# Token mixer, gated FFN, differential attention and top-two mixture of experts

A Trainium2 kernel in Tile, and a series of changes to it. Each change is traced through the code, then its result is given.

The kernel runs one layer stack over 256 tokens of width 1024: a recurrent mixer, a gated feed-forward block, differential attention and an eight-expert block with top-two routing. The residual `xr` stays in SBUF throughout, and most weights stream in through `wtile`, which loads a `raw` tile by DMA and splits each part into `whi` and `wlo`, so that `mm3` builds a precise product from three matmuls. Pools `raw` and `wp` hold two and three slots per tag, and the expert phase adds six slots in `raw3`. Matmul results gather in PSUM and are read out by ScalarE and VectorE. The framework records reads and writes of every tile, generates all semaphore waits, and hands a slot on only after every access to its former tile.

## The inputs

The reference program's inputs, by name, type and shape:

~~~text
x: float32 [1, 256, 1024]
positions: int32 [1, 256]
e_ln_mix: float32 [1, 1024]
e_w_in: float32 [1, 1024, 2816]
e_conv_w: float32 [1, 4, 512]
e_conv_b: float32 [1, 512]
e_gate_a_w: float32 [1, 8, 64, 64]
e_gate_a_b: float32 [1, 512]
e_gate_x_w: float32 [1, 8, 64, 64]
e_gate_x_b: float32 [1, 512]
e_lru_lambda: float32 [1, 512]
e_shift_mu: float32 [1, 1792]
e_w0: float32 [1, 512]
e_w2: float32 [1, 64, 512]
e_a0: float32 [1, 512]
e_a2: float32 [1, 64, 512]
e_g2: float32 [1, 128, 512]
e_k_k: float32 [1, 512]
e_k_a: float32 [1, 512]
e_r_k: float32 [1, 8, 64]
e_gn_w: float32 [1, 512]
e_gn_b: float32 [1, 512]
e_w_out: float32 [1, 1024, 1024]
e_ln_ffn: float32 [1, 1024]
e_ffn_gate: float32 [1, 1024, 2816]
e_ffn_up: float32 [1, 1024, 2816]
e_ffn_down: float32 [1, 2816, 1024]
o_ln_mix: float32 [1, 1024]
o_w_qkv: float32 [1, 1024, 3072]
o_q_norm: float32 [1, 64]
o_k_norm: float32 [1, 64]
o_lambda_q1: float32 [1, 64]
o_lambda_k1: float32 [1, 64]
o_lambda_q2: float32 [1, 64]
o_lambda_k2: float32 [1, 64]
o_subln: float32 [1, 128]
o_w_o: float32 [1, 1024, 1024]
o_ln_ffn: float32 [1, 1024]
o_router: float32 [1, 1024, 8]
o_moe_gate: float32 [1, 8, 1024, 3584]
o_moe_up: float32 [1, 8, 1024, 3584]
o_moe_down: float32 [1, 8, 3584, 1024]
~~~

## The kernel

This version passes the check below. Parts that the changes do not touch are left out, as marked.

~~~python
import math
from contextlib import ExitStack
import numpy as np
import concourse.bass as bass
import concourse.bacc as bacc
import concourse.tile as tile
from concourse import mybir
from concourse.bass_utils import run_bass_kernel_spmd
F32 = mybir.dt.float32
F32R = mybir.dt.float32r
I32 = mybir.dt.int32
U8 = mybir.dt.uint8
AF = mybir.ActivationFunctionType
ALU = mybir.AluOpType
AX = mybir.AxisListType
PSUM = bass.MemoryType.PSUM
D = 1024
T = 256
NE = 8
FFN = 2816
ED = 3584
LAMBDA_INIT = 0.8 - 0.6 * math.exp(-0.3)
RMS_EPS = 1e-6
GN_EPS = 64e-5
C_DECAY = math.exp(-0.5)
NEG = -1.0e30
CAP = 128
PC = {}
# ... lines 29 to 34 left out
NPC = _n
CF = {"ident": (0, 128), "blk2": (128, 2), "iota8": (130, 8), "freq": (138, 8), "su": (146, 128),
      "ones": (274, 128), "blk": (402, 128), "iota": (530, 128), "caus": (658, 256), "id32": (914, 32)}
NCF = 946
NCF0 = 146
LEVELS = (1, 2, 4, 8, 16)
NCI = 256 + 32 * len(LEVELS)
# ... lines 42 to 45 left out
    def put(name, v):
        a, w = CF[name]
        cf[:, a:a + w] = v
# ... lines 49 to 68 left out
def body(tc, I, out, stop=None):
    nc = tc.nc
    V, S, G, PE = nc.vector, nc.scalar, nc.gpsimd, nc.tensor
    with ExitStack() as ctx:
        def pool(st, name, bufs, **k):
            return st.enter_context(tc.tile_pool(name=name, bufs=bufs, reuse_waits="tile", **k))
        consts = pool(ctx, "consts", 1)
        resid = pool(ctx, "resid", 1)
        raws = [pool(ctx, "raw", 2)] * 2
        nraw = [0]
        xr = resid.tile([128, 2, D], F32, name="x")
        for t in range(2):
            nc.sync.dma_start(xr[:, t, :], I["x"][:, t, :])
        cf = consts.tile([128, NCF], F32, name="cf")
        pc = consts.tile([128, NPC], F32, name="pc")
        ci = consts.tile([128, NCI], U8, name="ci")
        nc.scalar.dma_start(cf[:, :NCF0], I["cf"][:, :NCF0])
        nc.scalar.dma_start(pc, I["pc"])
        def C(name):
            a, w = CF[name]
            return cf[:, a:a + w]
        def P(name, i=None):
            a, w = PC[name]
            return pc[:, a:a + w] if i is None else pc[:, a + i:a + i + 1]
        ident = C("ident")
        def split(hi, lo, src):
            S.activation(hi, src, AF.Copy)
            V.tensor_tensor(lo, src, hi.bitcast(F32), op=ALU.subtract)
        wps = [pool(ctx, "wp", 3)] * 3
        nw = [0]
        late = {}
        def wtile(src, parts, n=2048):
            raw = raws[nraw[0] % len(raws)].tile([128, 2048], F32, name="raw")
            nraw[0] += 1
            nc.sync.dma_start(raw[:, :n], src)
            w = n // parts
            res = []
            for i in range(parts):
                pl = wps[nw[0] % len(wps)]
                nw[0] += 1
                hi = pl.tile([128, w], F32R, name="whi")
                lo = pl.tile([128, w], F32R, name="wlo")
                if late and nw[0] in late:
                    with tc.issue_after(late[nw[0]]):
                        split(hi, lo, raw[:, i * w:(i + 1) * w])
                else:
                    split(hi, lo, raw[:, i * w:(i + 1) * w])
                res.append((hi, lo))
            return res
        def mm(o, l, r, start=True, stop=True):
            PE.matmul(o, l, r, start=start, stop=stop, skip_group_check=True)
        def mm3(o, lh, rh, start, stop):
            mm(o, lh[0], rh[0], start, False)
            mm(o, lh[0], rh[1], False, False)
            mm(o, lh[1], rh[0], False, stop)
        def rsqrt(pl, x, n, name):
            y = pl.tile([128, n], I32, name=name + "y")
            t = pl.tile([128, n], F32, name=name + "t")
            V.tensor_scalar(y, x.bitcast(I32), -0.5, 1597463007.0, op0=ALU.mult, op1=ALU.add)
            yf = y.bitcast(F32)
            for _ in range(3):
                V.tensor_tensor(t, yf, yf, op=ALU.mult)
                V.scalar_tensor_tensor(t, t, -0.5, x, op0=ALU.mult, op1=ALU.mult)
                V.scalar_tensor_tensor(yf, t, 1.5, yf, op0=ALU.add, op1=ALU.mult)
            return yf
        def x_part(hT, ps, tag, h, gain, ks=None):
            for k in (range(4 * h, 4 * h + 4, 2) if ks is None else ks):
                p = ps.tile([128, 2, T], F32, name=tag)
                for a in range(2):
                    for t in range(2):
                        PE.transpose(p[:, a, t * 128:(t + 1) * 128],
                                     xr[:, t, (k + a) * 128:(k + a + 1) * 128], ident)
                for a in range(2):
                    g = P(gain, k + a)
                    hi = hT[0][:, k + a, :]
                    if len(hT) == 1 and a == 1:
                        V.tensor_scalar(hi, p[:, a, :], g, None, op0=ALU.mult)
                        continue
                    S.activation(hi, p[:, a, :], AF.Copy, scale=g)
                    if len(hT) == 2:
                        V.scalar_tensor_tensor(hT[1][:, k + a, :], p[:, a, :], g, hi.bitcast(F32),
                                               op0=ALU.mult, op1=ALU.subtract)
        def sq_part(ss, h, junk):
            for t in range(2):
                S.activation(junk, xr[:, t, h * 512:(h + 1) * 512], AF.Square, accum_out=ss[:, h, t:t + 1])
        def rstd(pl, ss, name):
            V.tensor_tensor(ss[:, 0, :], ss[:, 0, :], ss[:, 1, :], op=ALU.add)
            V.tensor_scalar(ss[:, 0, :], ss[:, 0, :], 1.0 / D, RMS_EPS, op0=ALU.mult, op1=ALU.add)
            return rsqrt(pl, ss[:, 0, :], 2, name)
        def add_half(acc, h):
            w = slice(h * 512, (h + 1) * 512)
            for t in range(2):
                V.tensor_tensor(xr[:, t, w], acc[t], xr[:, t, w], op=ALU.add)
        def tok_steps(acc, aT, ks, wt, start, stop):
            for n, k in enumerate(ks):
                hi, lo = wt[n // 2]
                w = slice((n % 2) * 512, (n % 2 + 1) * 512)
                for t in range(2):
                    tt = slice(t * 128, (t + 1) * 128)
                    mm3(acc[t], (aT[0][:, k, tt], aT[1][:, k, tt]), (hi[:, w], lo[:, w]),
                        start and n == 0, stop and n == len(ks) - 1)
                yield
        def tok_mm(*a):
            run(tok_steps(*a))
        def run(g):
            for _ in g:
                pass
        def seq(*gens):
            for g in gens:
                yield from g
        def together(*gens):
            gens = list(gens)
            while gens:
                gens = [g for g in gens if next(g, g) is not g]
        def dump():
            nc.sync.dma_start(out.rearrange("(t p) d -> p t d", p=128), xr)
        hTp = pool(ctx, "hT", 1)
        def new_hT():
            return (hTp.tile([128, 8, T], F32R, name="hThi"), hTp.tile([128, 8, T], F32R, name="hTlo"))
        ssp = pool(ctx, "ssp", 2)
        with ExitStack() as st:
            one = pool(st, "m_one", 1)
            psw = pool(st, "m_psw", 2, space=PSUM)
            pse = pool(st, "m_pse", 2, space=PSUM)
            psi = [pool(st, f"m_psi{i}", 1, space=PSUM) for i in range(2)]
            psc = pool(st, "m_psc", 2, space=PSUM)
            hT = new_hT()
            with tc.tile_pool(name="m_n", bufs=1) as tp:
                ss = ssp.tile([128, 2, 2], F32, name="ss")
                junk = tp.tile([128, D], F32, name="junk")
                for t in range(2):
                    S.activation(junk, xr[:, t, :], AF.Square, accum_out=ss[:, 0, t:t + 1])
                V.tensor_scalar(ss[:, 0, :], ss[:, 0, :], 1.0 / D, RMS_EPS, op0=ALU.mult, op1=ALU.add)
                rs = rsqrt(ssp, ss[:, 0, :], 2, "rs")
                xn = tp.tile([128, 2, D], F32, name="xn")
                V.tensor_scalar(xn[:, 0, :], xr[:, 0, :], rs[:, 0:1], None, op0=ALU.mult)
                S.activation(xn[:, 1, :], xr[:, 1, :], AF.Copy, scale=rs[:, 1:2])
                for k in range(0, 8, 2):
                    p = pse.tile([128, 2, T], F32, name="pe")
                    for a in range(2):
                        for t in range(2):
                            PE.transpose(p[:, a, t * 128:(t + 1) * 128],
                                         xn[:, t, (k + a) * 128:(k + a + 1) * 128], ident)
                    for a in range(2):
                        g = P("ln0", k + a)
# ... lines 214 to 218 left out
            def load_w(i):
                wq[i] = wtile(I["w_in"][i], 2)
            def proj(i):
                if i // 2 not in wq:
                    load_w(i // 2)
                hi, lo = wq[i // 2][i % 2]
                p = psw.tile([128, T], F32, name="pw")
                for k in range(8):
                    w = slice(k * 128, (k + 1) * 128)
                    mm3(p, (hi[:, w], lo[:, w]), (hT[0][:, k, :], hT[1][:, k, :]), k == 0, k == 7)
                    if k in (2, 5):
                        yield
                yield
                return p
            load_w(0)
            load_w(1)
            lora = one.tile([128, 3, 512], F32, name="lora")
            nc.sync.dma_start(lora, I["lora"])
            nc.sync.dma_start(cf[:, NCF0:], I["cf"][:, NCF0:])
            with tc.tile_pool(name="m_ci", bufs=1) as tp:
                ci32 = tp.tile([128, NCI], I32, name="ci32")
# ... lines 240 to 242 left out
            dp = one.tile([128, 72], F32, name="dp")
            _d = [0]
            def dcol(n):
                a = _d[0]
                _d[0] += n
                return dp[:, a:a + n]
            def affine(name, n, a, b=0.0):
                c = dcol(n)
                V.tensor_scalar(c, P(name), a, b, op0=ALU.mult, op1=ALU.add)
                return c
# ... lines 253 to 278 left out
            zero = one.tile([128, 128], F32, name="zero")
            V.memset(zero, 0.0)
            def shifted(dst, p, i):
                S.activation(dst, p, AF.Copy, scale=omu[:, i:i + 1])
                V.scalar_tensor_tensor(dst[:, 1:], p[:, :T - 1], P("mu", i), dst[:, 1:],
                                       op0=ALU.mult, op1=ALU.add)
# ... lines 285 to 288 left out
            for i in range(4):
                t_ = ab.tile([128, 2, 2, 2, 2, 128], F32, name=f"AB{i}")
                G.memset(t_, 0.0)
                ABs.append(t_)
                t_ = ab.tile([128, 4, 128], F32, name=f"G{i}")
                G.memset(t_, 0.0)
                Gs.append(t_)
            for i in range(2):
                t_ = ab.tile([128, len(LEVELS), 4, 32], F32, name=f"X{i}")
# ... lines 298 to 300 left out
                t_ = ab.tile([64, 4, 64], F32, name=f"R64{i}")
                G.memset(t_, 0.0)
                R64s.append(t_)
            wa = one.tile([128, T], F32, name="wa")
            xg = one.tile([128, T], F32, name="xg")
            def low_rank():
                shifted(wa, (yield from proj(0)), 0)
                S.activation(wa[0:64], wa[0:64], AF.Tanh)
                shifted(xg, (yield from proj(1)), 1)
                S.activation(xg, xg, AF.Tanh, scale=0.5)
                V.tensor_scalar(xg, xg, 0.5, 0.5, op0=ALU.mult, op1=ALU.add)
            gw = one.tile([128, 2, 4, 128], F32, name="gw")
            yT = (one.tile([128, 8, T], F32R, name="yThi"), one.tile([128, 8, T], F32R, name="yTlo"))
            osb = one.tile([128, 2, 8, 64], F32, name="osb")
            mask = ci[:, 0:256][:, None, :].to_broadcast([128, 2, 256])
            st_ = [{} for _ in range(4)]
            def elem(hp):
                d = st_[hp]
                cs = slice(hp * 128, (hp + 1) * 128)
                k0 = wk.tile([128, T], F32, name="k0")
                shifted(k0, (yield from proj(2 + 3 * hp)), 6 + hp)
                r0 = wk.tile([128, T], F32, name="r0")
                shifted(r0, (yield from proj(3 + 3 * hp)), 2 + hp)
                v0 = wk.tile([128, T], F32, name="v0")
                shifted(v0, (yield from proj(4 + 3 * hp)), 10 + hp)
                pd = pse.tile([128, 2, T], F32, name="pe")
                mm(pd[:, 0, :], lora[:, 0, cs], wa)
                mm(pd[:, 1, :], lora[:, 1, cs], wa)
                ta = wk.tile([128, T], F32, name="ta", bufs=1)
                w = wk.tile([128, T], F32, name="tmp")
# ... lines 331 to 334 left out
                Wc = wk.tile([128, 2, 129], F32, name="Wc", bufs=1)
                Wi = wk.tile([128, 2, 128], F32, name="Wi", bufs=1)
                mid = wk.tile([128, 3], F32, name="mid", bufs=4)
# ... lines 338 to 346 left out
                sq = wk.tile([128, T], F32, name="tmp")
                S.activation(sq, k0, AF.Square, scale=P("k_k", hp))
                pn = pse.tile([128, 2, T], F32, name="pe")
# ... lines 350 to 352 left out
                kss = wk.tile([128, 4], F32, name="kss")
                V.tensor_scalar(kss, pn[:, 0, 0:4], 1e-24, None, op0=ALU.max)
                rn = rsqrt(wk, kss, 4, "kn")
                rnb = wk.tile([128, 4, 64], F32, name="rnb", bufs=1)
                S.activation(rnb, rn[:, :, None].to_broadcast([128, 4, 64]), AF.Copy)
                pn = pse.tile([128, 2, T], F32, name="pe")
# ... lines 359 to 361 left out
                kk = wk.tile([128, 2, 128], F32, name="kk", bufs=1)
# ... lines 363 to 365 left out
                ar = wk.tile([128, 2, 2, 128], F32, name="ar", bufs=4)
                V.scalar_tensor_tensor(ar[:, 0], kk, -1.0, Wc[:, :, 0:128], op0=ALU.mult, op1=ALU.mult)
                V.tensor_tensor(ar[:, 1], r0.rearrange("p (a b) -> p a b", a=2), Wc[:, :, 1:], op=ALU.mult)
                bw = wk.tile([128, 2, 128], F32, name="bw")
# ... lines 370 to 372 left out
                tk = wk.tile([128, T], F32, name="tmp")
                S.activation(tk, ta, AF.Identity, scale=kah[:, hp:hp + 1], bias=okah[:, hp:hp + 1])
                V.tensor_tensor(k0, k0, tk, op=ALU.mult)
                kw = wk.tile([128, 2, 128], F32, name="kw")
                V.tensor_tensor(kw, k0.rearrange("p (a b) -> p a b", a=2), Wi, op=ALU.mult)
                yield
                qb = wk.tile([128, T], F32, name="tmp")
                V.scalar_tensor_tensor(qb, r0, P("r_k", hp), k0, op0=ALU.mult, op1=ALU.mult)
                pb = pse.tile([128, 2, T], F32, name="pe")
                mm(pb[:, 0, :], C("blk"), qb)
                b_ = one.tile([128, T], F32, name=f"bon{hp}")
# ... lines 384 to 386 left out
            def ptile(hp):
                return psi[hp % 2].tile([128, 4, 128], F32, name="pi")
            def ctile():
                return psc.tile([128, 4, 128], F32, name="pc")
            def scores(hp):
                d = st_[hp]
                bw, kw, ar, v0 = d["bw"], d["kw"], d["ar"], d["v0"]
                AB = ABs[hp]
# ... lines 395 to 407 left out
                tok = ab.tile([128, 4, 128], F32, name="tok", bufs=4)
# ... lines 409 to 411 left out
            def inverse(hp):
# ... lines 413 to 415 left out
                def blk(i, n=32):
                    return slice(i * n, (i + 1) * n)
                def AT(c, rows, cols):
                    return ABs[hp][rows, 0, c // 2, c % 2, 0, cols]
                def blocks_mm(lhs, rhs):
                    p = ptile(hp)
                    for c in range(4):
                        for i in range(4):
                            mm(p[blk(i), c, 0:32], lhs(c, blk(i)), rhs(c, blk(i)))
                    return p[:, :, 0:32]
                R = None
                for n in range(nl):
                    Xp = blocks_mm(lambda c, b: AT(c, b, b), lambda c, b: id32[b] if n == 0 else R[b, c, :])
                    om = ci[:, 256 + 32 * n:288 + 32 * n][:, None, :].to_broadcast([128, 4, 32])
                    X = Xs[q][:, n]
# ... lines 431 to 434 left out
                    else:
                        Rp = blocks_mm(lambda c, b: Gm[b, c, :], lambda c, b: X[b, c, :])
                        R = wk.tile([128, 4, 32], F32, name=f"R{q}", bufs=1)
                        S.activation(R, Rp, AF.Copy)
                    Gm = wk.tile([128, 4, 32], F32, name=f"Gm{q}", bufs=1)
# ... lines 440 to 449 left out
                X = wk.tile([128, 4, 32], F32, name=f"R{q}", bufs=1)
# ... lines 451 to 466 left out
                X = wk.tile([128, 4, 64], F32, name=f"X64{q}", bufs=1)
# ... lines 468 to 474 left out
            def chain(hp):
                d = st_[hp]
                AB = ABs[hp]
                tok, ar, mid, Gf = d["tok"], d["ar"], d["mid"], Gs[hp]
                Sb = None
                for t in range(2):
# ... lines 481 to 487 left out
                    xs = wk.tile([128, 128], F32, name="xs", bufs=4)
# ... lines 489 to 494 left out
                    sa = wk.tile([128, 128], F32, name="sa", bufs=4)
# ... lines 496 to 498 left out
                    if t == 0:
                        mm(px[:, 2, :], tok[:, 3, :], vt, True, False)
                        mm(px[:, 2, :], tok[:, 2, :], sa, False, True)
                        Sb = wk.tile([128, 128], F32, name="Sb")
# ... lines 503 to 517 left out
            def gnorm(hp):
                o4 = osb[:, :, 2 * hp:2 * hp + 4, :]
                st8 = wk.tile([128, 2, 2, 4], F32, name="gst")
# ... lines 521 to 523 left out
                o2 = wk.tile([128, 2, 4, 64], F32, name="o2", bufs=1)
# ... lines 525 to 531 left out
                pg = pse.tile([128, 2, T], F32, name="pe")
# ... lines 533 to 536 left out
                pu = pse.tile([128, 2, T], F32, name="pe")
                for q in range(2):
                    mm(pu[:, q, :], lora[:, 2, (hp + q) * 128:(hp + q + 1) * 128], xg)
                for q in range(2):
                    hq = hp + q
                    y_ = wk.tile([128, T], F32, name="tmp")
# ... lines 543 to 546 left out
            hv_ = one.tile([128, 4, T], F32, name="hv")
            def lru(j):
                xc = wk.tile([128, T], F32, name="xc", bufs=1)
                tav = wk.tile([128, T], F32, name="tav", bufs=1)
                txv = wk.tile([128, T], F32, name="txv", bufs=1)
                av = wk.tile([128, T], F32, name="av", bufs=1)
# ... lines 553 to 558 left out
                pgt = psw.tile([128, 2, T], F32, name="pw")
# ... lines 560 to 565 left out
                a2 = wk.tile([128, T], F32, name="tmp2")
# ... lines 567 to 574 left out
            def lru_gate(*js):
              for j in js:
                p = yield from proj(18 + j)
                g2 = wk.tile([128, T], F32, name="tmp2")
                S.activation(g2, p, AF.Square)
                V.tensor_scalar(g2, g2, 0.044715, 1.0, op0=ALU.mult, op1=ALU.add)
                V.tensor_tensor(g2, g2, p, op=ALU.mult)
                S.activation(g2, g2, AF.Tanh, scale=math.sqrt(2.0 / math.pi))
                V.scalar_tensor_tensor(g2, g2, 1.0, p, op0=ALU.add, op1=ALU.mult)
                V.scalar_tensor_tensor(g2, g2, 0.5, hv_[:, j, :], op0=ALU.mult, op1=ALU.mult)
                split(yT[0][:, j, :], yT[1][:, j, :], g2)
                yield
            hT1 = new_hT()
            ss1 = ssp.tile([128, 2, 2], F32, name="ss")
            def out_half(kh):
                for h in range(2):
                    acc = [psw.tile([128, 512], F32, name="pw") for _ in range(2)]
                    yield from tok_steps(acc, yT, range(4 * kh, 4 * kh + 4), wtile(I["w_out"][2 * h + kh], 2), True, True)
                    add_half(acc, h)
                    if kh == 1:
                        x_part(hT1, pse, "pe", h, "ln1")
                        sq_part(ss1, h, wk.tile([128, 512], F32, name="o2", bufs=1))
            ch = [chain(hp) for hp in range(4)]
            def head(hp):
                yield from elem(hp)
                yield from scores(hp)
# ... lines 601 to 623 left out
        def tables():
            rows = tabp.tile([128, 5, 64], F32, name="rows")
            nc.scalar.dma_start(rows, I["rows"].broadcast_to([128, 5, 64]))
            posi = tabp.tile([128, 2], I32, name="posi")
            nc.scalar.dma_start(posi, I["pos"])
            posf = tabp.tile([128, 2], F32, name="posf")
            V.tensor_copy(posf, posi)
            ang = tabp.tile([128, 2, 8], F32, name="ang")
            for t in range(2):
                V.tensor_scalar(ang[:, t, :], C("freq"), posf[:, t:t + 1], None, op0=ALU.mult)
            rk = tabp.tile([128, 2, 8], F32, name="rk")
            MAGIC = 12582912.0
# ... lines 636 to 643 left out
            sn = tabp.tile([128, 2, 8], F32, name="sn")
            cn = tabp.tile([128, 2, 8], F32, name="cn")
# ... lines 646 to 649 left out
            tab = tabp.tile([128, 2, 4, 2, 8], F32, name="tab")
# ... lines 651 to 655 left out
            dots = tabp.tile([128, 2], F32, name="dots")
            for n in range(2):
                jk = tabp.tile([128, 64], F32, name="jk")
# ... lines 659 to 661 left out
            nlam = tabp.tile([128, 1], F32, name="nlam")
            V.tensor_tensor(nlam, dots[:, 1:2], dots[:, 0:1], op=ALU.subtract)
            V.tensor_scalar(nlam, nlam, LAMBDA_INIT, None, op0=ALU.subtract)
            subg = tabp.tile([128, 1], F32, name="subg")
            V.tensor_scalar(subg, P("sub"), 1.0 - LAMBDA_INIT, None, op0=ALU.mult)
            gb = tabp.tile([128, D], F32, name="gb")
            nc.scalar.dma_start(gb, I["ln3"].broadcast_to([128, D]))
            rt = tabp.tile([128, 8, NE], F32, name="rt")
# ... lines 670 to 674 left out
        comb = rout.tile([128, 2, NE], F32, name="comb")
        slot = rout.tile([128, 2, NE], F32, name="slot")
        cmax = rout.tile([128, 1], F32, name="cmax")
        cint = rout.tile([128, 1], I32, name="cint")
        m8 = rout.tile([128, 2, 8], F32, name="m8")
        i8 = rout.tile([128, 2, 8], mybir.dt.uint32, name="i8")
        f8 = rout.tile([128, 2, 8], F32, name="f8")
        o12 = rout.tile([128, 2, 2, NE], F32, name="o12")
        sel = rout.tile([128, 2, NE], F32R, name="sel")
        cr = rout.tile([128, 2, 128], F32R, name="cr")
        ge = rout.tile([128, 2, 2], F32, name="ge")
        with ExitStack() as st:
# ... lines 687 to 692 left out
            pr = pst.tile([128, 2, T], F32, name="pt")
            for t in range(2):
                mm(pr[:, 0, t * 128:(t + 1) * 128], rs[:, t:t + 1].to_broadcast([128, 128]), ident)
            rb = one.tile([128, T], F32, name="rb")
            S.activation(rb, pr[:, 0, :], AF.Copy)
            rb2 = rb[:, None, :].to_broadcast([128, 2, T])
            fT = (one.tile([128, 22, T], F32R, name="fThi"), one.tile([128, 22, T], F32R, name="fTlo"))
            def up(src):
                wt = wtile(src, 2)
                p = ps.tile([128, 2, T], F32, name="pu")
                for a in range(2):
                    hi, lo = wt[a]
                    for k in range(8):
                        w = slice(k * 128, (k + 1) * 128)
                        mm3(p[:, a, :], (hi[:, w], lo[:, w]), (hT[0][:, k, :], hT[1][:, k, :]), k == 0, k == 7)
                return p
            def down(acc, h, c):
                if c < 5:
                    wt = wtile(I["f_down"][h, c], 2)
                else:
                    wt = wtile(I["f_dtail"][h], 1, 1024)
                tok_mm(acc, fT, range(4 * c, min(4 * c + 4, 22)), wt, c == 0, c == 5)
            acc = [psa.tile([128, 512], F32, name=f"acc{t}") for t in range(2)]
            for j in range(11):
                pg = up(I["f_gate"][j])
                pu = up(I["f_up"][j])
                g = wk.tile([128, 2, T], F32, name="g")
                u = wk.tile([128, 2, T], F32, name="u")
# ... lines 721 to 730 left out
            ss2 = ssp.tile([128, 2, 2], F32, name="ss")
            for h in range(2):
                if h == 1:
                    acc = [psa.tile([128, 512], F32, name=f"acc{t}") for t in range(2)]
# ... lines 735 to 738 left out
                sq_part(ss2, h, wk.tile([128, 2, T], F32, name="u").rearrange("p a b -> p (a b)"))
        if stop == "ffn":
            return dump()
        with ExitStack() as st:
# ... lines 743 to 749 left out
            rs2 = ssp.tile([128, 2], F32, name="rs2")
            V.tensor_tensor(rs2, rs, rs, op=ALU.mult)
            V.tensor_scalar(rs2, rs2, 1.0 / 64, None, op0=ALU.mult)
            def qkv(j):
                pq = [psq.tile([128, 512], F32, name="pq") for _ in range(2)]
                for h in range(2):
                    tok_mm(pq, hT, range(4 * h, 4 * h + 4), wtile(I["w_qkv"][2 * j + h], 2), h == 0, h == 1)
                return pq
            oT = (one.tile([128, 8, T], F32R, name="oThi"), one.tile([128, 8, T], F32R, name="oTlo"))
            qT = [one.tile([128, 8, T], F32, name=f"qT{i}") for i in range(2)]
            vs = one.tile([128, 2, D], F32, name="vs")
            caus = C("caus")
            def qk_in(hh, d):
                d["ss"] = ss = wk.tile([128, 2, 2, 8], F32, name="qss")
                d["qs"] = qs = wk.tile([128, 2, 2, 8, 64], F32, name="qs")
                for q in range(2):
                    pq = qkv(2 * q + hh)
                    for t in range(2):
                        sq = wk.tile([128, 8, 64], F32, name="qsq")
                        S.activation(qs[:, q, t], pq[t].rearrange("p (g d) -> p g d", d=64), AF.Copy)
                        S.activation(sq, qs[:, q, t], AF.Square)
                        V.tensor_reduce(ss[:, q, t, :], sq, axis=AX.X, op=ALU.add)
            def qk_fin(hh, d):
# ... lines 773 to 779 left out
                for t in range(2):
# ... lines 781 to 783 left out
                    m = wk.tile([128, 4, 2, 8, 8], F32, name="rm", bufs=1)
# ... lines 785 to 789 left out
                    for q in range(2):
                        p = pss.tile([128, 4, 128], F32, name="pt")
# ... lines 792 to 794 left out
                        S.activation(qT[q][:, 4 * hh:4 * hh + 4, t * 128:(t + 1) * 128], p, AF.Copy,
                                     scale=P("qg" if q == 0 else "kg"))
            def v_in(hh):
                pq = qkv(4 + hh)
                for t in range(2):
                    S.activation(vs[:, t, hh * 512:(hh + 1) * 512], pq[t], AF.Copy, scale=rs[:, t:t + 1])
            cols = (slice(0, 128), slice(128, 384))
            aTs = [None] * 8
            def soft(h):
                mx = wk.tile([128, 4], F32, name="mx")
                sm = wk.tile([128, 4], F32, name="sm")
                s = wk.tile([128, 2, 384], F32, name="s")
                ps_ = [pss.tile([128, 384], F32, name="pt") for _ in range(2)]
# ... lines 808 to 811 left out
                for c in range(2):
                    for t in range(2):
                        V.tensor_tensor_reduce(out=s[:, c, cols[t]], in0=ps_[c][:, cols[t]],
                                               in1=caus[:, 128 - 128 * t:],
                                               scale=1.0, scalar=2 * NEG, op0=ALU.add, op1=ALU.max,
                                               accum_out=mx[:, 2 * t + c:2 * t + c + 1])
                V.tensor_scalar(mx, mx, -0.125, None, op0=ALU.mult)
# ... lines 819 to 832 left out
                pt = ps.tile([128, 4, 128], F32, name="pa")
                for b in range(3):
                    PE.transpose(pt[:, b, :], s[:, 0, b * 128:(b + 1) * 128], ident)
                aTs[h] = aT = wk.tile([128, 3, 128], F32, name="aT", bufs=6)
                S.activation(aT, pt[:, 0:3, :], AF.Copy)
                yield
            def weigh(h0):
                po = pso.tile([128, 2, 2, 128], F32, name="po")
                for a in range(2):
                    aT, vh = aTs[h0 + a], slice((h0 + a) * 128, (h0 + a + 1) * 128)
                    mm(po[:, a, 0, :], aT[:, 0, :], vs[:, 0, vh])
                    mm(po[:, a, 1, :], aT[:, 1, :], vs[:, 0, vh], True, False)
                    mm(po[:, a, 1, :], aT[:, 2, :], vs[:, 1, vh], False, True)
                ob = wk.tile([128, 2, 2, 128], F32, name="ob")
                sq = wk.tile([128, 2, 2, 128], F32, name="qsq")
                S.activation(ob, po, AF.Copy)
                S.activation(sq, ob, AF.Square)
                yield
                ss = wk.tile([128, 2, 2], F32, name="oss")
# ... lines 852 to 857 left out
                p = ps.tile([128, 2, 2, 128], F32, name="pa")
# ... lines 859 to 861 left out
                hi = oT[0][:, h0:h0 + 2, :]
                lo = oT[1][:, h0:h0 + 2, :]
                pf = p.rearrange("p a t d -> p a (t d)")
                S.activation(hi, pf, AF.Copy, scale=subg)
                V.scalar_tensor_tensor(lo, pf, subg, hi.bitcast(F32), op0=ALU.mult, op1=ALU.subtract)
            acc = []
            def w_o(h, kh):
                if kh == 0:
                    acc.append([psq.tile([128, 512], F32, name="pq") for _ in range(2)])
                tok_mm(acc[h], oT, range(4 * kh, 4 * kh + 4), wtile(I["w_o"][2 * h + kh], 2), kh == 0, kh == 1)
            def w_o_last():
                wt = wtile(I["w_o"][3], 2)
                for t in range(2):
                    tt = slice(t * 128, (t + 1) * 128)
                    for n in range(4):
                        hi, lo = wt[n // 2]
                        w = slice((n % 2) * 512, (n % 2 + 1) * 512)
                        mm3(acc[1][t], (oT[0][:, 4 + n, tt], oT[1][:, 4 + n, tt]), (hi[:, w], lo[:, w]), False, n == 3)
                    yield
            def logits(h, t):
                w = slice(h * 512, (h + 1) * 512)
                tt = slice(t * 128, (t + 1) * 128)
                V.tensor_tensor(xr[:, t, w], acc[h][t], xr[:, t, w], op=ALU.add)
                p = pss.tile([128, 4, 128], F32, name="pt")
                for k in range(4):
                    PE.transpose(p[:, k, :], xr[:, t, h * 512 + k * 128:h * 512 + (k + 1) * 128], ident)
                S.activation(rT[:, 4 * h:4 * h + 4, tt], p, AF.Copy)
                for k in range(4 * h, 4 * h + 4):
                    mm(pl[t][:, :NE], rT[:, k, tt], rt[:, k, :], k == 0, k == 7)
            def gained(h):
                w = slice(h * 512, (h + 1) * 512)
                for t in range(2):
                    xn = wk.tile([128, 512], F32, name="ob")
                    G.tensor_tensor(xn, xr[:, t, w], gb[:, w], op=ALU.mult)
                    split(xh[:, t, w], xl[:, t, w], xn)
                sq_part(ss3, h, wk.tile([128, 512], F32, name="qsq"))
            def stagger(gens):
                live = []
                for g in list(gens) + [None, None]:
                    if g is not None:
                        live.append(g)
                    live = [x for x in live if next(x, x) is not x]
                for g in live:
                    for _ in g:
                        pass
# ... lines 907 to 920 left out
            rT = one.tile([128, 8, T], F32, name="rT", tag="qT0")
            xh, xl = (v.rearrange("p k t -> p (k t)").rearrange("p (a d) -> p a d", a=2) for v in new_hT())
            ss3 = ssp.tile([128, 2, 2], F32, name="ss")
            pp = pso.tile([128, 3, NE], F32, name="po")
            w_o(0, 1)
            w_o1 = w_o_last()
            next(w_o1)
            pl = [psq.tile([128, 512], F32, name="pq") for _ in range(2)]
            for t in range(2):
                logits(0, t)
            next(w_o1)
            for t in range(2):
                logits(1, t)
                V.max(m8[:, t, :], pl[t][:, :NE])
                V.max_index(i8[:, t, :], m8[:, t, :], pl[t][:, :NE])
                V.tensor_copy(f8[:, t, :], i8[:, t, :])
                V.tensor_tensor(o12[:, t], f8[:, t, 0:2, None].to_broadcast([128, 2, NE]),
                                C("iota8")[:, None, :].to_broadcast([128, 2, NE]), op=ALU.is_equal)
                V.tensor_tensor(sel[:, t, :], o12[:, t, 0], o12[:, t, 1], op=ALU.add)
                mm(pp[:, t, :], cr[:, 0, :], sel[:, t, :], t == 0, True)
                routed = V.scalar_tensor_tensor(slot[:, t, :], pp[:, t, :], 1.0, sel[:, t, :].bitcast(F32),
                                                op0=ALU.add, op1=ALU.mult)
                if t == 0:
                    mm(pp[:, 1, :], cr[:, 1, :], sel[:, 0, :], True, False)
                    gained(0)
            gained(1)
            mm(pp[:, 2, :], cr[:, 1, :], sel[:, 0, :], True, False)
            mm(pp[:, 2, :], cr[:, 1, :], sel[:, 1, :], False, True)
            rs = rstd(ssp, ss3, "rs")
            V.tensor_reduce(cmax, pp[:, 2, :], axis=AX.X, op=ALU.max)
            V.tensor_copy(cint, cmax)
            V.tensor_tensor(ge[:, :, 1], m8[:, :, 1], m8[:, :, 0], op=ALU.subtract)
            V.tensor_tensor(ge[:, :, 1], ge[:, :, 1], rs, op=ALU.mult)
            S.activation(ge[:, :, 1], ge[:, :, 1], AF.Exp)
            V.tensor_scalar(ge[:, :, 0], ge[:, :, 1], 1.0, None, op0=ALU.add)
            V.reciprocal(ge[:, :, 0], ge[:, :, 0])
            V.tensor_tensor(ge[:, :, 1], ge[:, :, 1], ge[:, :, 0], op=ALU.mult)
            V.tensor_tensor(o12, o12, ge[:, :, :, None].to_broadcast([128, 2, 2, NE]), op=ALU.mult)
            V.tensor_tensor(comb, o12[:, :, 0], o12[:, :, 1], op=ALU.add)
        if stop == "attn":
            return dump()
        mid_st.close()
        with ExitStack() as st:
            wk = pool(st, "e_wk", 2)
            a_ = nraw[0] % len(raws)
            raws = raws[a_:] + raws[:a_] + [pool(st, "raw3", 6)] * 6
            nraw[0] = 0
            late.update({nw[0] + n: routed.ins for n in (3,4)})
            psg = pool(st, "e_psg", 1, space=PSUM)
            psd = pool(st, "e_psd", 2, space=PSUM)
            ps = pool(st, "e_ps", 2, space=PSUM)
            xg = wk.tile([128, 8, 2, 2 * CAP], F32R, name="xg", bufs=1)
            def gather(e, base):
                oh = wk.tile([128, 2, 2, CAP], F32R, name="oh", bufs=1)
                iot = C("iota")
                for t in range(2):
                    for a in range(2):
                        if base:
                            V.tensor_scalar(oh[:, t, a, :], iot, float(base), slot[:, t, e + a:e + a + 1],
                                            op0=ALU.add, op1=ALU.is_equal)
                        else:
                            V.tensor_scalar(oh[:, t, a, :], iot, slot[:, t, e + a:e + a + 1], None,
                                            op0=ALU.is_equal)
                for k in range(8):
                    p = ps.tile([128, 2, 2 * CAP], F32, name="pt")
# ... lines 986 to 990 left out
                p = ps.tile([128, 2, 2, 128], F32, name="pt")
# ... lines 992 to 994 left out
                oT = wk.tile([128, 2, 2, 128], F32R, name="ohT")
                S.activation(oT, p, AF.Copy)
                p = ps.tile([128, 2, 1], F32, name="pt")
# ... lines 998 to 1000 left out
                rg = wk.tile([128, 2, 1], F32, name="rg")
                V.tensor_copy(rg, p)
                return oT, rg
            def experts(base):
                nxt = gather(0, base)
                for e in range(NE):
# ... lines 1007 to 1010 left out
                    dn = [psd.tile([128, 512], F32, name=f"dn{h}") for h in range(2)]
                    hids = [None] * 7
                    def up(src, j, nm):
                        p = psg.tile([128, 512], F32, name=nm)
                        for h in range(2):
                            wt = wtile(I[src][e, 2 * j + h], 2)
                            for kk_ in range(4):
                                k = 4 * h + kk_
                                hi, lo = wt[kk_ // 2]
                                w = slice(kk_ % 2 * 512, (kk_ % 2 + 1) * 512)
                                mm3(p, (xg[:, k, 0, sl], xg[:, k, 1, sl]), (hi[:, w], lo[:, w]), k == 0, k == 7)
                        return p
                    def down(j):
                        hh = hids[j]
                        if j == 6 and e == NE - 1:
                            wt = [wtile(I["m_down"][e, 2 * j + c], 2) for c in range(2)]
                            for h in range(2):
                                for k in range(4):
                                    hi, lo = wt[k // 2][k % 2]
                                    w = slice(h * 512, (h + 1) * 512)
                                    mm3(dn[h], (hh[0][:, k, :], hh[1][:, k, :]), (hi[:, w], lo[:, w]), False, k == 3)
                            return
                        for c in range(2):
                            wt = wtile(I["m_down"][e, 2 * j + c], 2)
                            for kk_ in range(2):
                                k = 2 * c + kk_
                                hi, lo = wt[kk_]
                                for h in range(2):
                                    w = slice(h * 512, (h + 1) * 512)
                                    mm3(dn[h], (hh[0][:, k, :], hh[1][:, k, :]), (hi[:, w], lo[:, w]),
                                        j == 0 and k == 0, j == 6 and k == 3)
                    for j in range(7):
                        pg = up("m_gate", j, "pg")
                        pu = up("m_up", j, "pu")
                        sg = wk.tile([128, 512], F32, name="sg")
# ... lines 1046 to 1049 left out
                        p = ps.tile([128, 4, 128], F32, name="pt")
                        for b in range(4):
                            PE.transpose(p[:, b, :], sg[:, b * 128:(b + 1) * 128], ident)
                        hids[j] = (wk.tile([128, 4, CAP], F32R, name="hhi"), wk.tile([128, 4, CAP], F32R, name="hlo"))
                        split(hids[j][0], hids[j][1], p)
                        if j == 6 and a == 1 and e < NE - 1:
                            nxt = gather(e + 1, base)
                    down(6)
                    for h in range(2):
                        ww = slice(h * 512, (h + 1) * 512)
                        yh = wk.tile([128, 512], F32R, name="yh", bufs=1)
                        yl = wk.tile([128, 512], F32R, name="yl", bufs=1)
                        split(yh, yl, dn[h])
                        for t in range(2):
                            p = ps.tile([128, 512], F32, name="pt")
                            mm(p, oT[:, a, t, :], yh, True, False)
                            mm(p, oT[:, a, t, :], yl, False, True)
                            V.scalar_tensor_tensor(xr[:, t, ww], p, comb[:, t, e:e + 1], xr[:, t, ww],
                                                   op0=ALU.mult, op1=ALU.add)
                            if e == NE - 1:
                                nc.sync.dma_start(out[t * 128:(t + 1) * 128, ww], xr[:, t, ww])
            experts(0)
            cnt = nc.values_load(cint[0:1, 0:1], min_val=0, max_val=T)
            with tc.If(cnt > CAP):
                experts(CAP)
def _pack(inputs):
    f = {k: np.asarray(v) for k, v in inputs.items()}
    cf, ci = _shape_constants()
    A = {"cf": cf, "ci": ci}
    def cols(v):
        return v.reshape(-1, 128).T
    def blocks(w, nk, width):
        R, Cc = w.shape[-2:]
        lead = w.shape[:-2]
        n = len(lead)
        w = w.reshape(lead + (R // (128 * nk), nk, 128, Cc // width, width))
        w = w.transpose(tuple(range(n)) + (n + 3, n, n + 2, n + 1, n + 4))
        return np.ascontiguousarray(w).reshape(lead + (Cc // width * (R // (128 * nk)), 128, nk * width))
    def pairs(w):
        Cc = w.shape[1]
        w = w.reshape(8, 128, Cc // 256, 2, 128).transpose(2, 1, 3, 0, 4)
        return np.ascontiguousarray(w).reshape(Cc // 256, 128, 2048)
# ... lines 1092 to 1114 left out
    def put(name, v):
        a, n = PC[name]
        pcv[:, a:a + n] = v.reshape(128, n)
# ... lines 1118 to 1150 left out
def kernel(**inputs):
    A = _pack(inputs)
    nc = bacc.Bacc("TRN2", target_bir_lowering=False, num_devices=1)
    I = {k: nc.dram_tensor(k, v.shape, mybir.dt.from_np(v.dtype), kind="ExternalInput").ap() for k, v in A.items()}
    o = nc.dram_tensor("out_0_dram", (T, D), F32, kind="ExternalOutput").ap()
    with tile.TileContext(nc) as tc:
        body(tc, I, o)
    r = run_bass_kernel_spmd(nc, [A], core_ids=[0])
    return r.results[0]["out_0_dram"].reshape(1, T, D)
~~~

## The check

Each version is built for the chip and then run in the instruction-level simulator with its race detector on. The run must end, and the outputs must be finite and agree with the reference within bounds. A version can fail by a data race (a PSUM bank conflict among them), a semaphore race, a deadlock, NaN or inf, wrong values, a read of memory that it has not written, or a refusal by the build. The simulator fills memory that was never written with NaN and refuses most reads of bytes that still belong to an earlier tile. Tile gives a tile its slot at its first write; tiles of one tag take their slots in the order in which the code first writes them, while other ready work may be reordered; a deadlock over slots is found when the kernel is built.

## Change 1, to the kernel above

~~~diff
--- before.py
+++ after.py
@@ -965,7 +965,7 @@
             a_ = nraw[0] % len(raws)
             raws = raws[a_:] + raws[:a_] + [pool(st, "raw3", 6)] * 6
             nraw[0] = 0
-            late.update({nw[0] + n: routed.ins for n in (3,4)})
+            late.update({nw[0] + n: routed.ins for n in (2,3,4)})
             psg = pool(st, "e_psg", 1, space=PSUM)
             psd = pool(st, "e_psd", 2, space=PSUM)
             ps = pool(st, "e_ps", 2, space=PSUM)
~~~

The change adds the second weight part of the expert phase to `late`, so its `split` is also traced under `tc.issue_after` on `routed.ins`. Two things are to be checked: whether nothing that `routed` depends on needs a `whi`, `wlo` or `raw` slot that the held `split` must first free, and whether `routed.ins` is an earlier instruction on the engine that the `split` subtraction uses.

`tc.issue_after` ties only instructions on the engine of `routed.ins`. The copy into `hi` runs on ScalarE and stays free, and the subtraction that first writes `lo` is queued. While it waits, the second expert part keeps a `whi` slot and the `raw` tile of the first expert `wtile` call.

`routed` reads `pp` and `sel`. These come from `pl`, `acc` and the weights of `wtile(I["w_o"][3], 2)`, the last `wtile` call before the experts. The second expert part comes later in code order than both parts of that call. Every weight tile under `routed` is thus earlier in code order, and nothing on the way to `routed` asks for a slot that the held subtraction must free.

`nw[0] += 1` comes before the test, so key 2 matches the second part. After the loop `routed` names the `V.scalar_tensor_tensor` of t = 1, traced before `late.update`. The subtraction is also on `V` and is traced later, so the added edge runs from later to earlier work and closes no circle.

Verdict: it passes the check.

Result: the version passed the check.

## Change 2, to the kernel above

~~~diff
--- before.py
+++ after.py
@@ -887,7 +887,7 @@
                     PE.transpose(p[:, k, :], xr[:, t, h * 512 + k * 128:h * 512 + (k + 1) * 128], ident)
                 S.activation(rT[:, 4 * h:4 * h + 4, tt], p, AF.Copy)
                 for k in range(4 * h, 4 * h + 4):
-                    mm(pl[t][:, :NE], rT[:, k, tt], rt[:, k, :], k == 0, k == 7)
+                    mm(pl[:, t, :], rT[:, k, tt], rt[:, k, :], k == 0, k == 7)
             def gained(h):
                 w = slice(h * 512, (h + 1) * 512)
                 for t in range(2):
@@ -921,18 +921,18 @@
             rT = one.tile([128, 8, T], F32, name="rT", tag="qT0")
             xh, xl = (v.rearrange("p k t -> p (k t)").rearrange("p (a d) -> p a d", a=2) for v in new_hT())
             ss3 = ssp.tile([128, 2, 2], F32, name="ss")
-            pp = pso.tile([128, 3, NE], F32, name="po")
+            pl = pso.tile([128, 2, NE], F32, name="po")
+            pp = ps.tile([128, 3, NE], F32, name="pa")
             w_o(0, 1)
             w_o1 = w_o_last()
             next(w_o1)
-            pl = [psq.tile([128, 512], F32, name="pq") for _ in range(2)]
             for t in range(2):
                 logits(0, t)
             next(w_o1)
             for t in range(2):
                 logits(1, t)
-                V.max(m8[:, t, :], pl[t][:, :NE])
-                V.max_index(i8[:, t, :], m8[:, t, :], pl[t][:, :NE])
+                V.max(m8[:, t, :], pl[:, t, :])
+                V.max_index(i8[:, t, :], m8[:, t, :], pl[:, t, :])
                 V.tensor_copy(f8[:, t, :], i8[:, t, :])
                 V.tensor_tensor(o12[:, t], f8[:, t, 0:2, None].to_broadcast([128, 2, NE]),
                                 C("iota8")[:, None, :].to_broadcast([128, 2, NE]), op=ALU.is_equal)
~~~

The change replaces the two `psq` tiles of `pl` with one `[128, 2, NE]` tile from `pso` and moves `pp` to tag "pa" of `ps`. Two things are to be checked: whether `pp` gets a "pa" slot that no earlier tile still needs, and whether each half of `pl` keeps its partial sum from `logits(0, t)` until `logits(1, t)` adds to it.

`pp` is first written by `mm(pp[:, t, :], cr[:, 0, :], sel[:, t, :], t == 0, True)`, after `w_o(0, 1)` and `w_o_last` have read the `oT` that `weigh` fills. Earlier "pa" tiles end with the copy into `aT` and the writes of `hi` and `lo`. The slot is free by then.

`pl` is 2 * 8 fp32, 64 bytes per partition in one PSUM bank. `logits(0, 0)` sums k = 0 to 3 into `pl[:, 0, :]`. `logits(0, 1)` then issues k = 0 with `start` true on `pl[:, 1, :]`. The Trainium skill, page "PSUM — Partial Sum Buffer", states that such a matmul clears the written-bits of the whole 2 KiB bank in every quadrant it writes, and that a later matmul without the flag overwrites where a bit is clear.

All four quadrants are written, so the bits of `pl[:, 0, :]` go. In `logits(1, 0)` k = 4 overwrites the sum of k = 0 to 3, and only k = 5 to 7 add. Tokens 0 to 127 are routed on half of their features.

Verdict: it gives wrong values.

Result: the version gave wrong values.

~~~text
output 0 (1, 256, 1024): relative error 5.084e-01 (under 2e-2 is asked for); farthest at (0, 14, 1016): -9.330461502075195 for 45.090572357177734
~~~

## Change 3, to the kernel above

~~~diff
--- before.py
+++ after.py
@@ -108,11 +108,7 @@
                 nw[0] += 1
                 hi = pl.tile([128, w], F32R, name="whi")
                 lo = pl.tile([128, w], F32R, name="wlo")
-                if late and nw[0] in late:
-                    with tc.issue_after(late[nw[0]]):
-                        split(hi, lo, raw[:, i * w:(i + 1) * w])
-                else:
-                    split(hi, lo, raw[:, i * w:(i + 1) * w])
+                split(hi, lo, raw[:, i * w:(i + 1) * w])
                 res.append((hi, lo))
             return res
         def mm(o, l, r, start=True, stop=True):
~~~

The change removes the `late` branch from `wtile`, so every `split` is traced without `tc.issue_after`. Two things are to be checked: whether the subtraction in `split` still follows the writes of `raw` and `hi` that it reads, and whether the `whi`, `wlo` and `raw` slots can still be handed out in code order when expert weight splits may be scheduled before `routed`.

`raw` is written by `nc.sync.dma_start(raw[:, :n], src)` and `hi` by `S.activation(hi, src, AF.Copy)`. The subtraction reads both, and the framework turns each read-after-write into a wait whether or not a block surrounds the call. The edge that disappears carried no semaphore, so the data order stands.

Number the expert parts from 1; the parts of `wtile(I["w_o"][3], 2)` are then -1 and 0. With four slots per tag in all in `wps`, parts 1, 2, 3 and 4 follow parts -3, -2, -1 and 0, and part 5 follows part 1. A slot is handed on only when all accessors of its former tile are in the order.

Parts 1 to 4 may therefore be split ahead of `routed`, but only behind the `w_o` matmuls that free their slots, and those matmuls need neither `routed` nor an expert part. Part 5 waits for part 1's expert matmuls. Each expert `raw` tile is freed by its own two splits. Every wait points back in code order, and `late.update` is left as a dictionary write without a reader.

Verdict: it passes the check.

Result: the version passed the check.

## Change 4, on top of change 1

~~~diff
--- before.py
+++ after.py
@@ -892,9 +892,8 @@
                 w = slice(h * 512, (h + 1) * 512)
                 for t in range(2):
                     xn = wk.tile([128, 512], F32, name="ob")
-                    G.tensor_tensor(xn, xr[:, t, w], gb[:, w], op=ALU.mult)
+                    V.tensor_tensor(xn, xr[:, t, w], gb[:, w], op=ALU.mult)
                     split(xh[:, t, w], xl[:, t, w], xn)
-                sq_part(ss3, h, wk.tile([128, 512], F32, name="qsq"))
             def stagger(gens):
                 live = []
                 for g in list(gens) + [None, None]:
~~~

The change moves the multiplication in `gained` from `G` to `V` and drops the `sq_part` call on `ss3`. Two things are to be checked: whether `xn` is fully written by the `V` multiplication before `split` reads it, and whether every element of `ss3` that `rstd(ssp, ss3, "rs")` reads has been written by then.

`V.tensor_tensor(xn, xr[:, t, w], gb[:, w], op=ALU.mult)` writes all 512 columns of `xn`, from two operands of 512 columns each. `split` then reads `xn` on ScalarE and on `V`, and the framework makes both reads wait for that write. The change of engine leaves this order whole.

`ss3` is made by `ssp.tile([128, 2, 2], F32, name="ss")`. Its only writer ahead of `rstd` was the `accum_out=ss[:, h, t:t + 1]` of `sq_part`, in the calls from `gained(0)` and `gained(1)`. With that line gone, the first instruction to touch `ss3` is `V.tensor_tensor(ss[:, 0, :], ss[:, 0, :], ss[:, 1, :], op=ALU.add)`, which reads all four columns before anything has been stored there.

`ssp` has two slots, and `ss`, `ss1`, `ss2` and `ss3` share the tag, so `ss3` falls on bytes that held an earlier `ss` tile, `ss1` if the slots are used in turn. The read meets bytes of an earlier tile and is refused. A chip would be harmed too: `rs` would come from the stale values of another norm and scale `ge` wrongly.

Verdict: it reads memory that it has not written, or goes out of bounds.

Result: the version read memory that it had not written, or went out of bounds.

~~~text
RuntimeError: Attempt to read data for sbuf tensor ss_5760 (id: 681) accessed memory that's potentially conflicting with
  - ss_276 (line 588, 
~~~

## Change 5, to the kernel above

~~~diff
--- before.py
+++ after.py
@@ -921,7 +921,8 @@
             rT = one.tile([128, 8, T], F32, name="rT", tag="qT0")
             xh, xl = (v.rearrange("p k t -> p (k t)").rearrange("p (a d) -> p a d", a=2) for v in new_hT())
             ss3 = ssp.tile([128, 2, 2], F32, name="ss")
-            pp = pso.tile([128, 3, NE], F32, name="po")
+            pl = pso.tile([128, 2, NE], F32, name="po")
+            pp = ps.tile([128, 3, NE], F32, name="pa")
             w_o(0, 1)
             w_o1 = w_o_last()
             next(w_o1)
~~~

The change creates a `pl` tile in `pso`, moves `pp` to tag "pa" of `ps`, and leaves the later assignment of `pl` to two `psq` tiles in place. Two things are to be checked: whether every use of `pl` in `logits`, `V.max` and `V.max_index` reaches a written tile of matching shape, and whether `pp` gets a "pa" slot free of earlier tiles until `cmax` is reduced.

`logits` takes `pl` from the enclosing function, so the name is looked up when `logits` runs. The first call, `logits(0, t)`, comes after `pl = [psq.tile([128, 512], F32, name="pq") for _ in range(2)]`. Every `pl[t][:, :NE]` is therefore a [128, 8] slice of a `psq` tile, which fits `m8[:, t, :]`. Tokens t = 0 and t = 1 keep separate tiles, and k = 0 to 7 reach each one before `V.max` reads it. The `pso` tile is never written, so it never takes a slot.

Tag "pa" was used by `pt` in `soft`, last read by the copy into `aT`, and by `p` in `weigh`, last read by the writes of `hi` and `lo`. `w_o(0, 1)` and `w_o_last` read the `oT` from those writes, and `pp` is first written later still. Its 3 * 8 fp32 take 96 bytes, within one bank.

No printed line requests "pa" between `pp` and `V.tensor_reduce(cmax, pp[:, 2, :], axis=AX.X, op=ALU.max)`, and the expert phase rebinds `ps` to `e_ps`. `pp` keeps its slot to its last read.

Verdict: it passes the check.

Result: the version passed the check.

## Change 6, to the kernel above

~~~diff
--- before.py
+++ after.py
@@ -961,11 +961,9 @@
             return dump()
         mid_st.close()
         with ExitStack() as st:
+            raws = raws + [pool(st, "raw3", 6)] * 6
+            nraw[0] = 0
             wk = pool(st, "e_wk", 2)
-            a_ = nraw[0] % len(raws)
-            raws = raws[a_:] + raws[:a_] + [pool(st, "raw3", 6)] * 6
-            nraw[0] = 0
-            late.update({nw[0] + n: routed.ins for n in (3,4)})
             psg = pool(st, "e_psg", 1, space=PSUM)
             psd = pool(st, "e_psd", 2, space=PSUM)
             ps = pool(st, "e_ps", 2, space=PSUM)
~~~

The change opens `raw3` before `e_wk`, appends it to `raws` without rotating the list, and drops the `late.update` line. Two things are to be checked: whether writes into `raw3` and `e_wk` at their new places wait for the last accesses of the closed pools' tiles, and whether `wtile`, restarting at `nraw[0] = 0`, takes `raw` slots in an order that their releases can satisfy.

`raw3` and `e_wk` are both opened after the attention `ExitStack` has ended and after `mid_st.close()`. A closed tile's release depends on all its accessors, and those are traced before the expert phase. The first write into reused bytes waits for these releases, whichever of the two pools lies lower. None of those accessors needs an expert weight, so the waits cannot circle. `raw3` still takes 6 * 2048 * 4 bytes, 48 KiB per partition, so the space used is the same.

`raws` began as `[pool(ctx, "raw", 2)] * 2`, one pool listed twice; with `raw2` added later, rotating it by `a_` changes only the order of its entries. Without rotation, calls 0 and 1 use `raw`, calls 2 to 6 use `raw2`, calls 7 to 12 use the six slots of `raw3`, and call 13 returns to `raw`.

Calls 0 and 1 wait only for the splits of the `w_o(1, 0)` and `w_o(0, 1)` tiles, calls 2 to 6 for splits of earlier calls, and call 13 for the splits of call 0. With `late` empty, `if late and nw[0] in late:` is false and `split` is called plainly, still ordered by its reads of `raw` and `hi`, with the `whi` and `wlo` slots taken in code order.

Verdict: it passes the check.

Result: the version passed the check.
